# A change to a kernel

A Trainium2 kernel in raw Bass. Each change is traced through the code before it is run; then its result is given, and at the end why.

## The inputs

From the reference program:

~~~python
D_MODEL = 1024
BATCH = 1
SEQ = 1024
DEPTH = 1
DEC_BATCH = 8
DEC_SEQ = 1
PAST_LEN = 8192
PAGE_SIZE = 128
MIX_W = D_MODEL // 2
CHUNK = 128
A_GROUPS = 4
CONV_B = 3
POOL_WINDOWS = (2, 4, 8, 16)
POOL_CTX = 15
CONV_D = 31
N_BRANCH = 4
N_GROUPS_MOE = 4
EXPERTS_PER_GROUP = 8
N_EXPERTS = N_GROUPS_MOE * EXPERTS_PER_GROUP
TOP_K = 2
D_EXPERT = D_MODEL // 4
MOE_BLOCK = 128
EPS = 1e-6
D_IN = 2 * MIX_W + 3 * MIX_W + MIX_W + 2 * MIX_W + N_BRANCH * D_MODEL
SPLITS = (MIX_W, 2 * MIX_W, 3 * MIX_W, 4 * MIX_W, 5 * MIX_W, 6 * MIX_W, 7 * MIX_W, 8 * MIX_W)
kernel_name = 'hybrid_gmlp_conv_pool_conformer_hmoe_step'
~~~

The reference program's inputs, by name, type and shape:

~~~text
x_prompt: float32 [1, 1024, 1024]
x_sample: float32 [8, 1, 1024]
state_conv_b: float32 [1, 8, 2, 512]
state_pool: float32 [1, 8, 15, 512]
state_conv_d: float32 [1, 8, 30, 512]
c_prompt: float32 [1, 1024]
c_sample: float32 [8, 1024]
w_mod: float32 [1, 1024, 6144]
b_mod: float32 [1, 6144]
norm1_g: float32 [1, 1024]
norm2_g: float32 [1, 1024]
w_in: float32 [1, 1024, 8192]
a_ln_g: float32 [1, 512]
a_ln_b: float32 [1, 512]
a_ws: float32 [1, 4, 128, 128]
a_bs: float32 [1, 4, 128]
conv_b_w: float32 [1, 3, 512]
pool_w: float32 [1, 4, 128, 128]
pool_scale: float32 [1, 512]
conv_d_w: float32 [1, 31, 512]
conv_d_b: float32 [1, 512]
d_ln_g: float32 [1, 512]
d_ln_b: float32 [1, 512]
w_branch: float32 [1, 4, 512, 1024]
w_out: float32 [1, 1024, 1024]
w_rg: float32 [1, 1024, 4]
b_rg: float32 [1, 4]
w_re: float32 [1, 1024, 32]
b_re: float32 [1, 32]
w_eg: float32 [1, 32, 1024, 256]
w_eu: float32 [1, 32, 1024, 256]
w_ed: float32 [1, 32, 256, 1024]
final_g: float32 [1024]
~~~

## The kernel

This version passes the check below. Parts that the changes do not touch are left out, as marked.

~~~python
from contextlib import ExitStack
import numpy as np
import concourse.bass as bass
from concourse import mybir
F32 = mybir.dt.float32
F32R = mybir.dt.float32r
I32 = mybir.dt.int32
U32 = mybir.dt.uint32
ALU = mybir.AluOpType
ACT = mybir.ActivationFunctionType
AXX = mybir.AxisListType.X
P = 128
D = 1024
# ... lines 14 to 16 left out
T = LP + NS
NT = 3
TT = T // NT
W = 512
KW = W // P
NV = 1 + NS
CD = 31
PC = 15
EPS = 1e-6
SLAB = 2 * D
TILES = LP // P + 1
NE = 32
NG = 4
FE = 256
BLOCKS = 50
# ... lines 32 to 34 left out
YB = 6
EW = GUW + 2 * D
GLW = CD - 1 + T
SW = T + 32
MIX_PAIRS = {"D": 4, "A": 2, "B": 6, "C": 2}
N_GROUPS = 2 * (sum(MIX_PAIRS.values()) + 4 * KD)
Q0, q = {}, 0
for name_, pairs_ in (("D", 4), ("A", 2), ("gA", 8), ("B", 6), ("gB", 8), ("C", 2), ("gC", 8), ("gD", 8)):
    Q0[name_] = q
# ... lines 44 to 76 left out
        self.eng, self.sem, self.n = eng, sem, 0
# ... lines 78 to 82 left out
        self.base, self.first, self.per = self.n, first, per
        self.n = (i - first) * per + self.base
    def done(self, turns):
        self.n = self.base + turns * self.per
# ... lines 87 to 93 stand in the diff
    with ctx:
        def sem(name):
            return ctx.enter_context(nc.semaphore(name))
        def tensor(name, shape, dtype=F32, where=ctx):
            return where.enter_context(nc.sbuf_tensor(name, shape, dtype))
# ... lines 99 to 103 left out
        with ExitStack() as c3:
# ... lines 105 to 113 left out
            fg = tensor("fg", [P, D], F32, c3)
            x1 = tensor("x1", [P, YB, D], F32, c3)
            cs = tensor("cs", [P, 8], F32, c3)
# ... lines 117 to 127 left out
        y_hi, y_lo, xt, h2, turn, MK, rt, ri, r3 = area(
# ... lines 129 to 138 left out
        S = tensor("S", [P, 3 * SW])
        zeros = tensor("zeros", [P, 512])
        m, m_lo = area("area_m", KD * T, [("m", [P, KD * T], F32)], [("m_lo", [P, KD, T], F32R)])
        ps = ctx.enter_context(nc.psum_tensor("ps", [P, 8, 512], F32))
# ... lines 143 to 154 left out
        ident, ones = c("ident"), c("ones")
        cT = c("cT").rearrange("p (k v) -> p k v", k=KD)
        modT = c("modT").rearrange("p (n v) -> p n v", n=16)
        mod_rows = [S[:, at:at + 512] for at in (SW, SW + 512, 2 * SW + 512)]
        xT = G[:, 0:KD * T].rearrange("p (k t) -> p k t", k=KD)
        gl = G[:, 0:KW * GLW].rearrange("p (c t) -> p c t", c=KW)
        dc = G[:, KW * GLW:].rearrange("p (c t) -> p c t", c=KW)
# ... lines 162 to 188 left out
        def sbf(n, off=0, width=T):
            return S[:, n * SW + off:n * SW + off + width]
        def ln_row(n):
            return G[:, (n % KW) * T:(n % KW + 1) * T]
        def three(ap):
            return ap.rearrange("p (a t) -> p a t", a=NT)
        def pset(s):
            return ps[:, 3 * s:3 * s + 3, 0:TT]
# ... lines 197 to 203 left out
        mod_ready = sem("mod_ready")
        mod_turned = sem("mod_turned")
        mod_stored = sem("mod_stored")
# ... lines 207 to 223 left out
        gap_zero = sem("gap_zero")
# ... lines 225 to 227 left out
        grp = sem("grp")
        evac = [sem("evac0"), sem("evac1")]
        gate_prod = sem("gate_prod")
        gate_read = sem("gate_read")
        y_done = sem("y_done")
        y_f32 = sem("y_f32")
        pooled = sem("pooled")
        pool_prod = sem("pool_prod")
        ln_sq = sem("ln_sq")
        ln_prod = sem("ln_prod")
        ln_mean = sem("ln_mean")
        ln_in = sem("ln_in")
        ln_rstd = sem("ln_rstd")
# ... lines 241 to 271 left out
        mask_done = sem("mask_done")
        rank_prod = sem("rank_prod")
# ... lines 274 to 286 left out
        fg_in = sem("fg_in")
        g2_in = sem("g2_in")
        y1_in = [sem("y1_in%d" % j) for j in range(YB)]
        y2_in = [sem("y2_in%d" % j) for j in range(YB)]
        x1_in = [sem("x1_in%d" % j) for j in range(YB)]
# ... lines 292 to 298 stand in the diff
        x1d = nc.dram_tensor("x1_scratch", (T, D), F32).ap()
        h2d = nc.dram_tensor("h2_scratch", (T, D), F32).ap()
        yd = nc.dram_tensor("y_scratch", (BLOCKS * P, D), F32).ap()
        def tile_rows(t):
            return (t * P, P) if t < TILES - 1 else (LP, NS)
        def r(name):
            a, b = R3[name]
            return r3[:, a:b]
        def send(sp, t):
            at, n = tile_rows(t)
            sp.wait_ge(c_done, t + 1)
            sp.dma_start(O["y"][at:at + n, :], x1[0:n, t % YB, :]).then_inc(out_st[t % YB], 16)
        def load_x1(sp, t):
            at, n = tile_rows(t)
            sp.dma_start(x1[0:n, t % YB, :], x1d[at:at + n, :]).then_inc(x1_in[t % YB], 16)
# ... lines 314 to 325 left out
        def _(sp):
# ... lines 327 to 335 left out
            sp.dma_start(m[:, 0:KD * W], A["early"][:, 0:KD * W]).then_inc(wv_in, 16)
            sp.dma_start(m[:, KD * W:EARLY_LOADED], A["early"][:, KD * W:]).then_inc(early_in, 16)
            sp.dma_start(rawf, A["w_mix"][0]).then_inc(raw_in, 16)
            for j in range(8, 24):
                if j == 8:
                    sp.wait_ge(h_lo_done, KD)
                elif j == 10:
                    sp.wait_ge(wv_lo, 2)
                elif j >= 12:
                    sp.wait_ge(slab_used, j - 3)
                load_slab(j)
            sp.wait_ge(zeros_ready, 1)
            sp.dma_start(O["keep_b"], A["state_b"][:, 1:2, :]).then_inc(stored, 16)
            sp.dma_start(O["keep_p"], A["state_p"][:, 1:PC, :]).then_inc(stored, 16)
            sp.dma_start(O["keep_d"], A["state_d"][:, 1:CD - 1, :]).then_inc(stored, 16)
            pair, gpair = 0, 0
            for name in ("D", "A", "gA", "B", "gB", "C", "gC", "gD"):
                n = MIX_PAIRS.get(name, KD)
                src, at = (A["w_mix"], pair) if name in MIX_PAIRS else (A["w_gate"], gpair)
                q0 = Q0[name]
                width = src.shape[2]
                with sp.Fori(1 if name == "D" else 0, n) as i:
                    sp.wait_ge(hi_done, q0 + 2 * i)
                    sp.wait_ge(lo_done, q0 + 2 * i)
                    sp.dma_start(rawf[:, 0:width], src[bass.ds(at + i, 1)].rearrange("o p n -> (o p) n")
                                 ).then_inc(raw_in, 16)
                    if name not in MIX_PAIRS:
                        for a in range(2):
                            sp.dma_start(yd[bass.ds((i + (MIN_BLOCKS + gpair)) * P, P), a * 512:(a + 1) * 512],
                                         zeros[:, :]).then_inc(y_zero, 16)
                if name in MIX_PAIRS:
                    pair += n
                else:
                    gpair += n
                if name == "D":
                    for s in range(2):
                        sp.wait_ge(mod_ready, s + 2)
                        sp.dma_start(modd[s], mod_rows[s + 1]).then_inc(mod_stored, 16)
# ... lines 374 to 380 stand in the diff
            sp.wait_ge(tails_p, 1)
            sp.dma_start(O["tail_p"], tail_p).then_inc(stored, 16)
            def load_wo(k):
# ... lines 384 to 387 left out
            def load_x(t):
                at, n = tile_rows(t)
# ... lines 390 to 394 left out
            sp.wait_ge(grp, N_GROUPS)
            sp.wait_ge(mod_stored, 32)
# ... lines 397 to 421 left out
            sp.wait_ge(rank_prod, 1)
# ... lines 423 to 445 left out
            sp.dma_start(fg[:, :], A["final_g"]).then_inc(fg_in, 16)
# ... lines 447 to 453 left out
            for j in range(YB):
                sp.wait_ge(out_st[j], 16 * (2 if j + YB < TILES else 1))
            sp.wait_ge(stored, 16 * 7)
        @block.tensor
        def _(pe):
            pe.wait_ge(small_in, 16)
            def mod_slab(j):
                pe.wait_ge(slab_in[j if j < 8 else j % 4], 16 if j < 8 else 16 * (j // 4))
                k = j % KD
                for q in range(4):
                    mmi = pe.matmul(ps[32 * q:32 * q + 32, 7 if j // KD == 2 else 6, :], cT[:, k, :],
                                    slab[j][:, q * 512:(q + 1) * 512], start=(k == 0), stop=(k == KD - 1))
                mmi.then_inc(slab_used, 1)
            for j in range(8):
                mod_slab(j)
                if j == 3:
                    pe.wait_ge(sq_added, KD - 1)
                    for a in range(NT):
                        mmi = pe.matmul(ps[:, a, 0:TT], ones, sbf(2, a * TT, TT), start=True, stop=True)
                    mmi.then_inc(sq_prod, 1)
            pe.wait_ge(mod_ready, 1)
            for n in range(4):
                mmi = pe.transpose(ps[:, 7, n * P:(n + 1) * P], mod_rows[0][:, n * P:(n + 1) * P], ident)
            mmi.then_inc(mod_turned, 1)
            for t in range(TILES):
# ... lines 479 to 483 left out
                for k in range(KD):
# ... lines 485 to 487 left out
                    for x, (l, w) in enumerate(((h_hi, wvh), (h_hi, wvl), (h_lo, wvh))):
                        mmi = pe.matmul(ps[0:n, 3 * (t % 2), :], l[:, k, at:at + n], w[:, k, :],
                                        start=(k == 0 and x == 0), stop=(k == KD - 1 and x == 2))
                mmi.then_inc(v_prod, 1)
# ... lines 492 to 494 left out
            def group(q, s, before, rh, rl, nk):
# ... lines 496 to 498 left out
                for k in range(nk):
                    for x, (w, rr) in enumerate(((w_hi, rh), (w_hi, rl), (w_lo, rh))):
                        for a in range(NT):
                            mmi = pe.matmul(ps[:, 3 * s + a, 0:TT], w[:, s, k, :], rr[:, k, a, :],
                                            start=(k == 0 and x == 0), stop=(k == nk - 1 and x == 2))
                mmi.then_inc(grp, 1)
            def pairs_of(name, first=0):
                q0 = Q0[name]
                gates = name[0] == "g"
                with pe.Fori(first, MIX_PAIRS.get(name, KD)) as i:
                    group(q0 + 2 * i, 0, evacuated(q0) + i, h3h, h3l, KD)
                    if gates:
                        pe.wait_ge(y_done, KW * (1 + "ABCD".index(name[1])))
# ... lines 512 to 517 left out
            pe.wait_ge(mod_ready, 3)
            for g in range(KW):
# ... lines 520 to 525 left out
                pe.wait_ge(evac[s], evacuated(q))
                pe.matmul(ps[:, 3 * s, 400:400 + NS], e("vs")[0:NS, g * P:(g + 1) * P], ident[0:NS, 0:NS],
                          start=True, stop=True).then_inc(gate_prod, 1)
                group(q, s, evacuated(q), h3h, h3l, KD)
# ... lines 530 to 532 left out
            def pool_mix(ch):
                s = ch % 2
                pe.wait_ge(pooled, ch + 1)
                for a in range(NT):
                    mmi = pe.matmul(ps[:, 3 * s + a, 0:TT], poolw[:, ch, :],
# ... lines 538 to 544 stand in the diff
                    elif ch == 0:
# ... lines 546 to 561 stand in the diff
            pool_mix(3)
            pe.wait_ge(y_done, 3 * KW)
            group(Q0["gC"] + 1, 1, evacuated(Q0["gC"] + 1), yh3, yl3, KW)
            pairs_of("gC", 1)
            pairs_of("gD")
            def project(t):
                at, n = tile_rows(t)
                b = 2 * (t % 2)
                if t < 2:
                    pe.wait_ge(evac[t], evacuated(N_GROUPS - 2 + t) + 1)
                else:
                    pe.wait_ge(o_read, t - 1)
                for k in range(KD):
# ... lines 575 to 577 left out
                    for x, (l, w) in enumerate(((m_hi, wo_hi), (m_hi, wo_lo), (m_lo, wo_hi))):
                        for a in range(2):
                            mmi = pe.matmul(ps[0:n, b + a, :], l[:, k, at:at + n], w[:, k, a * 512:(a + 1) * 512],
                                            start=(k == 0 and x == 0), stop=(k == KD - 1 and x == 2))
                mmi.then_inc(o_prod, 1)
            def turn_h2(t):
# ... lines 584 to 587 left out
                for k in range(KD):
                    mmi = pe.transpose(ps[:, 4 + k // 4, (k % 4) * P:(k % 4) * P + n],
                                       h2[0:n, t % 2, k * P:(k + 1) * P], ident[0:n, 0:n])
                mmi.then_inc(h2_turned, 1)
            def logits(t):
                at, n = tile_rows(t)
                pe.wait_ge(h2T_done, t + 1)
                if t:
                    pe.wait_ge(logit_read, t)
                else:
                    pe.wait_ge(r3_in, 16)
                for k in range(KD):
# ... lines 600 to 605 stand in the diff
                if t > 1:
# ... lines 607 to 620 stand in the diff
            pe.wait_ge(hot_done, 1)
            for j in range(2 * TILES):
                mmi = pe.matmul(ps[:, 6, 0:BLOCKS], in_place[:, j, :], in_block[:, j, :],
                                start=(j == 0), stop=(j == 2 * TILES - 1))
            mmi.then_inc(table_prod, 1)
# ... lines 626 to 628 left out
            def turn(i, s, first=False):
# ... lines 630 to 633 left out
                for k in range(KD):
                    mmi = pe.transpose(ps[:, k // 4, (k % 4) * P:(k % 4 + 1) * P], xg[:, s, k * P:(k + 1) * P], ident)
                mmi.then_inc(turned, 1)
            def turn_hidden(b):
                pe.wait_ge(hm_done, b + 1)
                for f in range(2):
                    mmi = pe.transpose(ps[:, 4, f * P:(f + 1) * P], hm[:, f * P:(f + 1) * P], ident)
                mmi.then_inc(hm_turned, 1)
            def gate_up(i, s):
# ... lines 643 to 646 left out
                for k in range(KD):
                    mmi = pe.matmul(ps[:, 2 + s, :], xgT[:, s, k, :], wv[:, k, :], start=(k == 0), stop=(k == KD - 1))
                mmi.then_inc(gu_prod, 1)
            def down(b, i, s, first=False):
# ... lines 651 to 655 left out
                for a in range(2):
                    for f in range(2):
                        mmi = pe.matmul(ps[:, 5 + a, :], hmT[:, f, :], wv[:, f, a * 512:(a + 1) * 512],
                                        start=(f == 0), stop=(f == 1))
                mmi.then_inc(y_prod, 1)
# ... lines 661 to 677 left out
        def _(act):
            act.wait_ge(x_in, 16)
            act.wait_ge(small_in, 16)
            for k in range(KD):
                if k >= 2:
                    act.wait_ge(sq_added, max(1, k - 2))
                act.activation(sbf(k % 2), xT[:, k, :], ACT.Square).then_inc(sq_ready, 1)
            act.wait_ge(rstd_in, 1)
            act.activation(sbf(0), sbf(0), ACT.Sqrt).then_inc(rstd_ready, 1)
            act.wait_ge(h_f32, 1)
            act.activation(h_hi[:, :, LP:T], h_f[:, :, LP:T], ACT.Copy).then_inc(h_hi_done, 1)
            for k in range(KD):
                act.activation(h_hi[:, k, 0:LP], xT[:, k, 0:LP], ACT.Identity, bias=modT[:, k, 0:1],
                               scale=modT[:, 8 + k, 0:1]).then_inc(h_hi_done, 1)
                if k in (2, 5):
                    half = slice((k // 3) * KD * W // 2, (k // 3 + 1) * KD * W // 2)
                    act.wait_ge(wv_in, 16)
                    act.activation(y_hi[:, half], e("wv")[:, half], ACT.Copy).then_inc(wv_hi, 1)
            def split_hi(pr, s, wait=True):
                act.wait_ge(raw_in, 16 * (pr + 1))
                if wait:
                    act.wait_ge(grp, 2 * pr + s - 1)
                act.activation(w_hi[:, s, :, :].rearrange("p k n -> p (k n)"), raw[:, s, :], ACT.Copy
                               ).then_inc(hi_done, 1)
            for t in range(TILES):
# ... lines 703 to 709 left out
                act.activation(sbf(s, 0, W)[0:n], ps[0:n, 3 * s, :], ACT.Gelu_apprx_tanh,
                               accum_out=st[0:n, 4 * s:4 * s + 1]).then_inc(evac[s], 1)
                act.wait_ge(v_dve, 2 * t + 1)
                act.activation(sbf(2, 0, W)[0:n], sbf(s, 0, W)[0:n], ACT.Square,
                               accum_out=st[0:n, 4 * s + 1:4 * s + 2]).then_inc(v_act, 1)
                act.wait_ge(v_dve, 2 * t + 2)
# ... lines 716 to 731 stand in the diff
                               scale=c("ws00")[:, g:g + 1])
                act.activation(three(sbf(s)), pset(s), ACT.Gelu_apprx_tanh).then_inc(evac[s], 1)
                split_hi(q // 2 + 1, s)
            def merged_hi(j):
                act.wait_ge(m_ready, j + 1)
                act.activation(m_hi[:, bass.ds(j, 1), :].rearrange("p o t -> p (o t)"),
                               mm[:, bass.ds(j, 1), :].rearrange("p o t -> p (o t)"), ACT.Copy).then_inc(m_hi_done, 1)
            def gates(name):
                q0 = Q0[name]
                def pair(i, more=True):
                    act.wait_ge(grp, q0 + 2 * i + 1)
                    act.wait_ge(evac[1], evacuated(q0 + 1) + i)
                    act.activation(three(sbf(0)), pset(0), ACT.Sigmoid).then_inc(evac[0], 1)
                    if more:
                        split_hi(q0 // 2 + i + 1, 0)
                        act.wait_ge(grp, q0 + 2 * i + 2)
                        split_hi(q0 // 2 + i + 1, 1)
                act.wait_ge(y_done, KW * (1 + "ABCD".index(name[1])))
# ... lines 750 to 760 left out
            for j in range(3 * KW):
                q, s = Q0["B"] + j, j % 2
                act.wait_ge(grp, q + 1)
                if j % 3 == 0:
                    act.wait_ge(evac[(q - 2) % 2] if j else evac[1], evacuated(q - 2) + 1 if j else evacuated(q - 1) + 1)
                    act.activation(three(sbf(0)), pset(s), ACT.Copy).then_inc(evac[s], 1)
# ... lines 767 to 786 stand in the diff
                               scale=c("dlg")[:, ch:ch + 1]).then_inc(ln_y, 1)
            gates("gC")
            act.wait_ge(ln_y, KW)
            act.wait_ge(grp, Q0["gD"])
            for ch in range(KW):
                act.activation(yh[:, ch, :], dc[:, ch, :], ACT.Copy).then_inc(ln_y, 1)
            gates("gD")
            act.wait_ge(grp, N_GROUPS - 1)
            for k in range(KD):
# ... lines 796 to 798 left out
                act.activation(wo_hi[:, k, :], wo_raw[k % 3], ACT.Copy).then_inc(wo_hi_done, 1)
            def normalise(t):
                n, s = tile_rows(t)[1], t % 2
                act.wait_ge(x1_done, t + 1)
                act.activation(sq[0:n, :], xt[0:n, s, :], ACT.Square, accum_out=rt[0:n, 140:141]).then_inc(x1_sq, 1)
                act.wait_ge(x1_var, t + 1)
                act.activation(rt[0:n, 141:142], rt[0:n, 141:142], ACT.Sqrt).then_inc(x1_rstd, 1)
# ... lines 806 to 837 left out
            def silu(b, s, used=True):
# ... lines 839 to 841 left out
                act.activation(sg[:, :], ps[:, 2 + s, 0:FE], ACT.Silu).then_inc(silu_done, 1)
            def store(b, s):
                act.wait_ge(y_copied, b + 1)
                act.dma_start(yd[bass.ds(b * P, P), :], yb[:, s, :]).then_inc(y_out[s], 16)
# ... lines 846 to 860 left out
            def scale_y1(t):
                n, j = tile_rows(t)[1], t % YB
                act.wait_ge(y1_in[j], 16 * (t // YB + 1))
                act.activation(y12[0:n, j, 0, :], y12[0:n, j, 0, :], ACT.Copy, scale=wts[0:n, 0, t:t + 1]
                               ).then_inc(y1_scaled, 1)
            scale_y1(0)
            for t in range(TILES + 1):
                if t + 1 < TILES:
                    scale_y1(t + 1)
                if t < TILES:
                    n, j = tile_rows(t)[1], t % YB
                    act.wait_ge(c_sq_in, t + 1)
                    act.activation(y12[0:n, j, 0, :], x1[0:n, j, :], ACT.Square, accum_out=cs[0:n, 2 * (t % 2):2 * (t % 2) + 1]
                                   ).then_inc(c_sq, 1)
                if t:
# ... lines 876 to 881 stand in the diff
            pool.wait_ge(early_in, 16)
            pool.affine_select(out=aws, in_=aws, compare_op=ALU.is_ge, fill=0.0, base=0,
                               pattern=[[0, KW], [1, P]], channel_multiplier=-1).then_inc(masked, 1)
            for a in range(2):
                half = slice(a * KD * W // 2, (a + 1) * KD * W // 2)
# ... lines 887 to 889 left out
            def split_lo(pr, s, wait=True):
                pool.wait_ge(raw_in, 16 * (pr + 1))
                pool.wait_ge(hi_done, 2 * pr + s + 1)
                if wait:
                    pool.wait_ge(grp, 2 * pr + s - 1)
# ... lines 895 to 897 left out
            pool.wait_ge(mod_ready, 3)
# ... lines 899 to 912 left out
            def gather(i, s, used=True):
# ... lines 914 to 916 left out
                pool.tensor_copy(idx[:, s:s + 1], table[:, bass.ds(b, 1)]).then_inc(idx_done, 1)
                pool.wait_ge(idx_done, b + 1)
                pool.sem_inc(gathers, 1)
                pool.indirect_dma_start(
                    xg[:, s, :], None, h2d, bass.IndirectOffsetOnAxis(ap=idx[:, s:s + 1].bitcast(U32), axis=0)
# ... lines 922 to 926 left out
                with pool.If(i < rest + 1):
                    gather(i, 1)
                    gather(i + 1, 0)
# ... lines 930 to 936 stand in the diff
                for ch, got in enumerate((y1_in, y2_in)):
                    j = ch * TILES + t
                    pool.indirect_dma_start(
# ... lines 940 to 945 stand in the diff
            link = steps.link
            SUB, ADD, MUL = ALU.subtract, ALU.add, ALU.mult
            tt, ts, stt, cp = dve.tensor_tensor, dve.tensor_scalar, dve.scalar_tensor_tensor, dve.tensor_copy
            for k in range(1, KD):
# ... lines 950 to 952 left out
                tt(sbf(2), sbf(0 if k == 1 else 2), sbf(k % 2), ADD).then_inc(sq_added, 1)
            dve.wait_ge(sq_prod, 1)
            ts(three(sbf(0)), pset(0), 1.0 / D, EPS, MUL, ADD).then_inc(evac[0], 1)
            dve.wait_ge(evac[0], 1)
            dve.reciprocal(sbf(0), sbf(0)).then_inc(rstd_in, 1)
            dve.wait_ge(rstd_ready, 1)
            for k in range(KD):
                tt(xT[:, k, :], xT[:, k, :], sbf(0), MUL).then_inc(scaled, 1)
            def modulation(s, scale):
# ... lines 962 to 965 left out
                dve.engine_nop().then_inc(mod_ready, 1)
# ... lines 967 to 977 left out
            for k in range(KD):
                hk = h_f[:, k, :]
                ts(hk[:, 0:LP], xT[:, k, 0:LP], modT[:, 8 + k, 0:1], modT[:, k, 0:1], MUL, ADD).then_inc(h_f32, 1)
                dve.wait_ge(h_f32, k + 2)
                dve.wait_ge(h_hi_done, k + 2)
                tt(h_lo[:, k, :], hk, h_hi[:, k, :].bitcast(F32), SUB).then_inc(h_lo_done, 1)
            dve.wait_ge(early_in, 16)
            for t in range(TILES):
# ... lines 986 to 989 left out
                ts(v, v, w[:, 3:4], None, ADD).then_inc(v_dve, 1)
                dve.wait_ge(v_act, 2 * t + 1)
                link(ts(w[:, 2:3], w[:, 1:2], 1.0 / W, EPS, MUL, ADD))
                dve.reciprocal(w[:, 2:3], w[:, 2:3]).then_inc(v_dve, 1)
                dve.wait_ge(v_act, 2 * t + 2)
                link(stt(v, v, w[:, 2:3], e("alg")[0:n], MUL, MUL))
# ... lines 996 to 1002 left out
            for ch in range(KW):
                scr = sbf(2, 0, NS * (CD - 1)).rearrange("p (b l) -> p b l", b=NS)
                link(tt(scr, st_d[:, ch], cdw[:, ch, 0:CD - 1].unsqueeze(1).to_broadcast([P, NS, CD - 1]), MUL))
                link(dve.tensor_reduce(dsums[:, ch, :], scr, AXX, ADD))
# ... lines 1007 to 1016 stand in the diff
            for g in range(KW):
                q, s = Q0["A"] + g, g % 2
                dve.wait_ge(gate_prod, g + 1)
                if g:
                    dve.wait_ge(y_done, g)
                tt(sbf(2, 0, LP).rearrange("p (a n t) -> p a n t", a=2, n=4), ps[:, 6:8, :].rearrange("p a (n t) -> p a n t", n=4),
                   abs_[:, g, :].unsqueeze(1).unsqueeze(1).to_broadcast([P, 2, 4, P]), ADD).then_inc(gate_read, 1)
                dve.wait_ge(gate_read, g + 1)
                dve.wait_ge(evac[s], evacuated(q) + 1)
                link(tt(sbf(2, 0, LP), sbf(2, 0, LP), sbf(s, 0, LP), MUL))
                link(tt(sbf(2, LP, NS), smp[:, s, :], sbf(s, LP, NS), MUL))
                split_y(g, sbf(2))
            dve.wait_ge(y_done, KW)
            def tap(ch, l):
                x = gl[:, ch, :]
                link(stt(dc[:, ch, 0:LP], gl[:, ch, bass.ds(l, LP)], cdw[:, ch, bass.ds(l, 1)], dc[:, ch, 0:LP],
# ... lines 1033 to 1037 left out
            def merge(name, i, j):
                q0 = Q0[name]
                dve.wait_ge(grp, q0 + 2 * i + 2)
                dve.wait_ge(evac[0], evacuated(q0) + i + 1)
                mj = mm[:, bass.ds(j, 1), :].rearrange("p o t -> p (o t)")
                if name == "gA":
                    tt(three(mj), pset(1), three(sbf(0)), MUL).then_inc(evac[1], 1)
                else:
                    tt(three(sbf(1)), pset(1), three(sbf(0)), MUL).then_inc(evac[1], 1)
                    dve.wait_ge(evac[1], evacuated(q0 + 1) + i + 1)
                    if name == "gD":
                        tt(mj, mj, sbf(1), ADD).then_inc(m_ready, 1)
# ... lines 1050 to 1052 left out
            def merged_lo(j):
                dve.wait_ge(m_hi_done, j + 1)
                one = lambda ap: ap[:, bass.ds(j, 1), :].rearrange("p o t -> p (o t)")
                tt(one(m_lo), one(mm), one(m_hi).bitcast(F32), SUB).then_inc(m_lo_done, 1)
# ... lines 1057 to 1080 left out
            for ch in range(KW):
                q = Q0["B"] + 3 * ch
                cx, o = sbf(1, 0, T + 2), sbf(2)
                dve.wait_ge(grp, q + 2)
                dve.wait_ge(evac[q % 2], evacuated(q) + 1)
                s = (q + 1) % 2
                tt(three(cx[:, 2:]), pset(s), three(sbf(0)), MUL).then_inc(evac[s], 1)
                dve.wait_ge(evac[s], evacuated(q + 1) + 1)
                if ch:
                    dve.wait_ge(y_done, KW + ch)
                link(ts(o[:, 0:LP], cx[:, 0:LP], cbw[:, 0, ch:ch + 1], None, MUL))
                link(ts(o[:, LP:T], st_b[:, ch, :, 0], cbw[:, 0, ch:ch + 1], None, MUL))
                link(stt(o[:, 0:LP], cx[:, 1:LP + 1], cbw[:, 1, ch:ch + 1], o[:, 0:LP], MUL, ADD))
                link(stt(o[:, LP:T], st_b[:, ch, :, 1], cbw[:, 1, ch:ch + 1], o[:, LP:T], MUL, ADD))
                link(stt(o, cx[:, 2:], cbw[:, 2, ch:ch + 1], o, MUL, ADD))
                link(cp(tail_b[:, ch, :], cx[:, LP:LP + 10]))
                s = (q + 2) % 2
                dve.wait_ge(grp, q + 3)
                tt(three(o), pset(s), three(o), MUL).then_inc(evac[s], 1)
                dve.wait_ge(evac[s], evacuated(q + 2) + 1)
                split_y(ch, o)
            dve.wait_ge(y_done, 2 * KW)
            dve.engine_nop().then_inc(tails_b, 1)
# ... lines 1104 to 1119 stand in the diff
                x0 = sbf(0, 0, PC + T)
                dve.wait_ge(evac[s], evacuated(q) + 1)
                if ch:
                    dve.wait_ge(y_done, 2 * KW + ch)
                src, width = x0, 1
                for d in range(ch + 1):
                    dst = sbf(1 + d % 2, 0, PC + T)
# ... lines 1127 to 1129 left out
                p = sbf(pooled_in(ch), 0, PC + T)
                link(stt(p[:, PC:X], src[:, PC:X], 1.0 / width, x0[:, PC:X], MUL, SUB))
                link(tt(p[:, PC:2 * PC], src[:, PC:2 * PC], inv[:, ch, :], MUL))
                link(tt(p[:, PC:2 * PC], p[:, PC:2 * PC], x0[:, PC:2 * PC], SUB))
# ... lines 1134 to 1144 stand in the diff
            dve.wait_ge(ln_rstd, 2)
            for ch in range(KW):
                tt(dc[:, ch, :], dc[:, ch, :], ln_row(1), MUL).then_inc(ln_norm, 1)
            gates("gC")
            for ch in range(KW):
                dve.wait_ge(ln_y, KW + ch + 1)
                tt(yl[:, ch, :], dc[:, ch, :], yh[:, ch, :].bitcast(F32), SUB).then_inc(y_done, 1)
            gates("gD")
            for k in range(1, KD, 2):
                dve.wait_ge(wo_hi_done, k + 1)
                tt(wo_lo[:, k, :], wo_raw[k % 3], wo_hi[:, k, :].bitcast(F32), SUB).then_inc(wo_lo_done[1], 1)
            dve.wait_ge(rows_in, 16 * 3)
            dve.wait_ge(r3_in, 16)
            M1, M2, MS = (MK[:, j, :].rearrange("p (t e) -> p t e", t=TILES) for j in range(3))
# ... lines 1159 to 1162 left out
            def residual(t):
# ... lines 1164 to 1172 left out
                tt(two(h2[0:n, s, :]), ps[0:n, 2 * s:2 * s + 2, :], two(R[0:n, 0, :]), MUL).then_inc(o_read, 1)
# ... lines 1174 to 1179 left out
                dve.reciprocal(z[:, 141:142], z[:, 141:142]).then_inc(x1_var, 1)
# ... lines 1181 to 1183 left out
            def route(t):
# ... lines 1185 to 1188 left out
                tt(z[:, 0:36], ps[0:n, 6, 0:36], r("br")[0:n], ADD).then_inc(logit_read, 1)
# ... lines 1190 to 1194 left out
                ts(z[:, 142:143], z[:, 48:49], -1.0, None, MUL).then_inc(gexp_in, 1)
# ... lines 1196 to 1201 left out
                tt(z[:, 144:145], z[:, 105:106], z[:, 104:105], SUB).then_inc(eexp_in, 1)
# ... lines 1203 to 1206 left out
                tt(MS[0:n, t, :], M1[0:n, t, :], M2[0:n, t, :], ADD).then_inc(mask_done, 1)
# ... lines 1208 to 1217 left out
            dve.wait_ge(rank_prod, 1)
# ... lines 1219 to 1230 left out
            ts(rt[:, BE:BE + 1], rt[:, BE:BE + 1], float(NE - 1), None, ALU.min).then_inc(expert_in, 1)
# ... lines 1232 to 1235 left out
            cp(block_e[:, 0:BLOCKS], ps[:, 5, 0:BLOCKS]).then_inc(blocks_done, 1)
# ... lines 1237 to 1260 left out
            cp(table[:, :], ps[:, 6, 0:BLOCKS]).then_inc(table_done, 1)
# ... lines 1262 to 1264 left out
            def hidden(b, s):
                dve.wait_ge(silu_done, b + 1)
                tt(hm[:, :], ps[:, 2 + s, FE:2 * FE], sg[:, :], MUL).then_inc(hm_done, 1)
            def hidden_columns(b):
                dve.wait_ge(hm_turned, b + 1)
                cp(hmT[:, :, :].rearrange("p f n -> p (f n)"), ps[:, 4, 0:2 * P]).then_inc(hmT_done, 1)
            def copy_y(b, i, s, used=True):
# ... lines 1272 to 1274 left out
                cp(two(yb[:, s, :]), ps[:, 5:7, :]).then_inc(y_copied, 1)
# ... lines 1276 to 1290 left out
                    hidden_columns(2 * i)
                    hidden(2 * i + 1, 1)
                    copy_y(2 * i, i, 0)
# ... lines 1294 to 1300 stand in the diff
                dve.wait_ge(y1_scaled, t + 1)
                dve.wait_ge(y2_in[j], 16 * (t // YB + 1))
                link(stt(b_, b_, wts[0:n, 1, t:t + 1], a, MUL, ADD))
                link(tt(b_, b_, g2r[0:n, 0 if t < TILES - 1 else 1, :], MUL))
# ... lines 1305 to 1318 stand in the diff
                if t:
                    last_norm(t - 1)
def kernel(**inputs):
# ... lines 1322 to 1349 left out
    small = fill(COLS, LOADED, dict(
        ident=eye, ones=np.ones((P, P), f), cT=cT, cbw=np.moveaxis(chan(a["conv_b_w"][0], KW), 2, 1), cdw=chan(a["conv_d_w"][0], KW),
# ... lines 1352 to 1354 left out
    early = fill(ECOLS, EARLY_LOADED, dict(
        wv=kmaj(a["w_in"][0][:, W:2 * W]), st_d=chan(a["state_conv_d"][0], KW), st_p=chan(a["state_pool"][0], KW),
        alg=rep(a["a_ln_g"][0]), alb=rep(a["a_ln_b"][0]), aws=ws.transpose(2, 0, 1), abs=rep(a["a_bs"][0])))
    w_in = kmaj(a["w_in"][0])
    def cols(first, n=P):
        return w_in[:, :, first:first + n].reshape(P, -1)
# ... lines 1361 to 1367 stand in the diff
    order += [pin + ch * P for ch in range(KW)]
    w_mix = np.stack([cols(o) for o in order]).reshape(-1, 2, P, KD * P).transpose(0, 2, 1, 3).reshape(-1, P, 2 * KD * P)
    w_gate = np.stack([np.concatenate([cols(8 * W + br * D + j * P), kmaj(a["w_branch"][0, br][:, j * P:(j + 1) * P]
                                                                     ).reshape(P, -1)], axis=1)
                       for br in range(4) for j in range(KD)])
    gu = np.concatenate([a["w_eg"][0], a["w_eu"][0]], axis=2).reshape(NE, KD, P, 2 * FE).transpose(0, 2, 1, 3)
    dn = a["w_ed"][0].reshape(NE, 2, P, D).transpose(0, 2, 1, 3)
    routing = np.zeros((P, R3W), f)
    routing[:, slice(*R3["tri"])] = np.triu(np.ones((P, P), f), 1)
    routing[:, slice(*R3["iota"])] = np.arange(NE)
# ... lines 1378 to 1408 left out
~~~

## The check

Each version is built for the chip and then run in the instruction-level simulator with its race detector on. The run must end, and the outputs must be finite and agree with the reference within bounds. A version can fail by a data race, a semaphore race, a deadlock, NaN or inf, wrong values, a read of memory that it has not written, or a refusal by the build. The simulator fills memory that was never written with NaN and refuses most reads of bytes that still belong to an earlier tile.

## Change 1, to the kernel above

~~~diff
--- before.py
+++ after.py
@@ -87,7 +87,9 @@
 def evacuated(q):
     n = (6 if q % 2 == 0 else 4) + q // 2
     if q >= Q0["C"]:
-        n += 1 + min(2, (q - Q0["C"]) // 2)
+        n += min(2, (q - Q0["C"]) // 2)
+        if q % 2:
+            n += min(2, (q - Q0["C"] + 1) // 2)
     return n
 def build(nc, A, O):
     ctx = ExitStack()
@@ -292,7 +294,7 @@
         y1_scaled = sem("y1_scaled")
         c_sq_in, c_sq = sem("c_sq_in"), sem("c_sq")
         c_var, c_rstd = sem("c_var"), sem("c_rstd")
-        c_done = sem("c_done")
+        c_normed, c_done = sem("c_normed"), sem("c_done")
         out_st = [sem("out_st%d" % j) for j in range(YB)]
         y12 = we[:, :, :].rearrange("p a n -> p (a n)").rearrange("p (t c n) -> p t c n", t=YB, c=2)
         modd = nc.dram_tensor("mod_scratch", (2, P, 512), F32).ap()
@@ -374,7 +376,7 @@
                     sp.wait_ge(v_done, TILES)
                     sp.dma_start(O["v_s"], e("vs")[0:NS, :]).then_inc(stored, 16)
                 if name == "gA":
-                    sp.wait_ge(evac[0], evacuated(8))
+                    sp.wait_ge(evac[1], evacuated(9))
                     sp.dma_start(O["tail_d"], gl[:, :, LP:LP + CD - 1 + NS]).then_inc(stored, 16)
             sp.wait_ge(tails_b, 1)
             sp.dma_start(O["tail_b"], tail_b).then_inc(stored, 16)
@@ -538,7 +540,7 @@
                                     sbf(pooled_in(ch), PC + a * TT, TT), start=True, stop=True)
                 mmi.then_inc(pool_prod, 1)
             def ln_sums(which):
-                pe.wait_ge(evac[which], evacuated(Q0["C"] + which) - 1)
+                pe.wait_ge(evac[1], evacuated(Q0["C"] + 1 + 2 * which) - 1)
                 for ch in range(KW):
                     if which == 1:
                         pe.wait_ge(ln_sq, ch + 1)
@@ -546,16 +548,17 @@
                         pe.wait_ge(ln_in, 1)
                     for a in range(NT):
                         rhs = dc[:, ch, a * TT:(a + 1) * TT] if which == 0 else ln_row(ch + 1)[:, a * TT:(a + 1) * TT]
-                        mmi = pe.matmul(ps[:, 3 * which + a, 0:TT], ones, rhs, start=(ch == 0), stop=(ch == KW - 1))
+                        mmi = pe.matmul(ps[:, 3 + a, 0:TT], ones, rhs, start=(ch == 0), stop=(ch == KW - 1))
                     mmi.then_inc(ln_prod, 1)
             for ch in range(KW):
                 q = Q0["C"] + ch
-                if ch < 2:
-                    ln_sums(ch)
+                if ch == 1:
+                    ln_sums(0)
                 if ch == 2:
                     pool_mix(0)
                 if ch == 3:
                     pool_mix(1)
+                    ln_sums(1)
                 group(q, ch % 2, evacuated(q), h3h, h3l, KD)
             pool_mix(2)
             group(Q0["gC"], 0, evacuated(Q0["gC"]), h3h, h3l, KD)
@@ -600,6 +603,13 @@
                     mmi = pe.matmul(ps[0:n, 6, 0:36], h2T[:, k, 0:n], r("wr").rearrange("p (k n) -> p k n", k=KD)[:, k, :],
                                     start=(k == 0), stop=(k == KD - 1))
                 mmi.then_inc(logit_prod, 1)
+            MS = MK[:, 2, :].rearrange("p (t e) -> p t e", t=TILES)
+            def ranks(t):
+                pe.wait_ge(mask_done, min(t + 1, TILES))
+                for u in range(min(t + 1, TILES)):
+                    mmi = pe.matmul(ps[:, 7, t * NE:(t + 1) * NE], r("tri") if u == t else ones, MS[:, u, :],
+                                    start=(u == 0), stop=(u == min(t, TILES - 1)))
+                return mmi
             for t in range(TILES + 2):
                 if t < TILES:
                     project(t)
@@ -607,14 +617,10 @@
                     logits(t - 2)
                 if 0 < t <= TILES:
                     turn_h2(t - 1)
-            pe.wait_ge(mask_done, TILES)
-            MS = MK[:, 2, :].rearrange("p (t e) -> p t e", t=TILES)
-            for t in range(TILES + 1):
-                for u in range(min(t + 1, TILES)):
-                    last = u == min(t, TILES - 1)
-                    mmi = pe.matmul(ps[:, 7, t * NE:(t + 1) * NE], r("tri") if u == t else ones, MS[:, u, :],
-                                    start=(u == 0), stop=last)
-            mmi.then_inc(rank_prod, 1)
+                if t > 2:
+                    ranks(t - 3)
+            ranks(TILES - 1)
+            ranks(TILES).then_inc(rank_prod, 1)
             pe.wait_ge(expert_in, 1)
             pe.matmul(ps[:, 5, 0:BLOCKS], rt[:, BE:BE + 1].to_broadcast([P, P]), ident[:, 0:BLOCKS], start=True, stop=True
                       ).then_inc(expert_prod, 1)
@@ -716,16 +722,16 @@
                 act.activation(st[0:n, 4 * s + 2:4 * s + 3], st[0:n, 4 * s + 2:4 * s + 3], ACT.Sqrt).then_inc(v_act, 1)
             act.wait_ge(v_done, TILES)
             with act.Fori(0, 4) as i:
+                act.wait_ge(grp, 2 * i + 1)
+                act.wait_ge(evac[1], evacuated(1) + i)
+                act.activation(three(sbf(0)), pset(0), ACT.Sigmoid).then_inc(evac[0], 1)
                 split_hi(i + 1, 0)
-                act.wait_ge(grp, 2 * i + 2)
-                act.wait_ge(evac[0], evacuated(0) + i)
-                act.activation(three(sbf(0)), pset(1), ACT.Sigmoid).then_inc(evac[1], 1)
                 split_hi(i + 1, 1)
             for g in range(KW):
                 q, s = Q0["A"] + g, g % 2
                 act.wait_ge(grp, q + 1)
                 if g < 2:
-                    act.wait_ge(evac[0], evacuated(6) + 1)
+                    act.wait_ge(evac[1], evacuated(7) + 1)
                 else:
                     act.wait_ge(y_done, g - 1)
                 act.activation(smp[:, s, :], ps[:, 3 * s, 400:400 + NS], ACT.Identity, bias=c("bs00")[:, g:g + 1],
@@ -767,20 +773,20 @@
                 split_hi(q // 2 + 1, s)
             gates("gB")
             for ch in range(KW):
-                act.wait_ge(ln_mean, ch + 1)
-                act.activation(ln_row(ch + 1), dc[:, ch, :], ACT.Square).then_inc(ln_sq, 1)
-            for ch in range(KW):
                 q, s = Q0["C"] + ch, ch % 2
-                if ch == 1:
-                    act.wait_ge(ln_rstd, 1)
-                    act.activation(ln_row(1), ln_row(1), ACT.Sqrt).then_inc(ln_rstd, 1)
                 act.wait_ge(grp, q + 1)
                 if ch:
-                    act.wait_ge(y_done, 2 * KW + ch)
+                    act.wait_ge(pooled, ch)
                 else:
                     act.wait_ge(gap_zero, 1)
                 act.activation(three(sbf(0, PC)), pset(s), ACT.Copy).then_inc(evac[s], 1)
                 split_hi(q // 2 + 1, s)
+                if ch == 1:
+                    for j in range(KW):
+                        act.wait_ge(ln_mean, j + 1)
+                        act.activation(ln_row(j + 1), dc[:, j, :], ACT.Square).then_inc(ln_sq, 1)
+            act.wait_ge(ln_rstd, 1)
+            act.activation(ln_row(1), ln_row(1), ACT.Sqrt).then_inc(ln_rstd, 1)
             for ch in range(KW):
                 act.wait_ge(ln_norm, ch + 1)
                 act.activation(dc[:, ch, :], dc[:, ch, :], ACT.Silu, bias=c("dlb")[:, ch:ch + 1],
@@ -876,6 +882,9 @@
                     n, v = tile_rows(t - 1)[1], 2 * ((t - 1) % 2) + 1
                     act.wait_ge(c_var, t)
                     act.activation(cs[0:n, v:v + 1], cs[0:n, v:v + 1], ACT.Sqrt).then_inc(c_rstd, 1)
+                    act.wait_ge(c_rstd, t)
+                    x = x1[0:n, (t - 1) % YB, :]
+                    act.activation(x, x, ACT.Copy, scale=cs[0:n, v:v + 1]).then_inc(c_normed, 1)
         @block.gpsimd
         def _(pool):
             pool.memset(zeros[:, :], 0.0).then_inc(zeros_ready, 1)
@@ -930,7 +939,7 @@
             pool.wait_ge(y_out[0], 16 * rest + 16)
             pool.wait_ge(y_out[1], 16 * rest + 16)
             pool.sem_inc(gathers, 1)
-            for t in range(TILES):
+            def gather_y(t):
                 n, s = tile_rows(t)[1], t % YB
                 if t >= YB:
                     pool.wait_ge(c_done, t - YB + 1)
@@ -940,6 +949,15 @@
                         y12[0:n, s, ch, :], None, yd,
                         bass.IndirectOffsetOnAxis(ap=slots[0:n, j:j + 1].bitcast(U32), axis=0)
                     ).then_inc(got[s], 16)
+            for t in range(YB):
+                gather_y(t)
+            pool.wait_ge(fg_in, 16)
+            for t in range(TILES):
+                n, x = tile_rows(t)[1], x1[0:tile_rows(t)[1], t % YB, :]
+                pool.wait_ge(c_normed, t + 1)
+                pool.tensor_tensor(x, x, fg[0:n, :], ALU.mult).then_inc(c_done, 1)
+                if t + YB < TILES:
+                    gather_y(t + YB)
         @block.vector
         def _(dve):
             steps = Steps(dve, dve_step)
@@ -1007,10 +1025,11 @@
                 link(dve.tensor_reduce(psums[:, ch, :], st_p[:, ch, :, PC + 1 - 2 ** (ch + 1):PC], AXX, ADD))
             link(dve.memset(gl[:, :, 0:CD - 1], 0.0))
             with dve.Fori(0, 4) as i:
-                dve.wait_ge(evac[1], evacuated(1) + 1 + i)
-                tt(three(gl[:, bass.ds(i, 1), CD - 1:].rearrange("p o t -> p (o t)")), pset(0), three(sbf(0)), MUL
-                   ).then_inc(evac[0], 1)
-            dve.wait_ge(evac[0], evacuated(8))
+                dve.wait_ge(evac[0], evacuated(0) + 1 + i)
+                dve.wait_ge(grp, 2 * i + 2)
+                tt(three(gl[:, bass.ds(i, 1), CD - 1:].rearrange("p o t -> p (o t)")), pset(1), three(sbf(0)), MUL
+                   ).then_inc(evac[1], 1)
+            dve.wait_ge(evac[1], evacuated(9))
             def split_y(ch, src):
                 link(cp(yh[:, ch, :], src))
                 tt(yl[:, ch, :], src, yh[:, ch, :].bitcast(F32), SUB).then_inc(y_done, 1)
@@ -1104,16 +1123,9 @@
             gates("gB", (2, 3))
             dve.wait_ge(stored, 16 * 5)
             dve.engine_nop().then_inc(ln_in, 1)
+            dve.memset(sbf(0, 0, PC), 0.0).then_inc(gap_zero, 1)
             dve.wait_ge(ln_prod, KW)
-            ts(three(ln_row(0)), pset(0), 1.0 / W, None, MUL).then_inc(evac[0], 1)
-            dve.wait_ge(evac[0], evacuated(Q0["C"]))
-            for ch in range(KW):
-                tt(dc[:, ch, :], dc[:, ch, :], ln_row(0), SUB).then_inc(ln_mean, 1)
-            dve.wait_ge(ln_prod, 2 * KW)
-            ts(three(ln_row(1)), pset(1), 1.0 / W, EPS, MUL, ADD).then_inc(evac[1], 1)
-            dve.wait_ge(evac[1], evacuated(Q0["C"] + 1))
-            dve.reciprocal(ln_row(1), ln_row(1)).then_inc(ln_rstd, 1)
-            dve.memset(sbf(0, 0, PC), 0.0).then_inc(gap_zero, 1)
+            ts(three(ln_row(0)), pset(1), 1.0 / W, None, MUL).then_inc(evac[1], 1)
             X = PC + LP
             for ch in range(KW):
                 q, s = Q0["C"] + ch, ch % 2
@@ -1134,11 +1146,20 @@
                 link(tt(p[:, X:X + NS], psums[:, ch, :], x0[:, X:X + NS], ADD))
                 link(cp(tail_p[:, ch, :], x0[:, LP:LP + PC + NS]))
                 stt(p[:, X:X + NS], p[:, X:X + NS], 1.0 / width, x0[:, X:X + NS], MUL, SUB).then_inc(pooled, 1)
+                if ch == 0:
+                    dve.wait_ge(evac[1], evacuated(Q0["C"] + 1))
+                    for j in range(KW):
+                        tt(dc[:, j, :], dc[:, j, :], ln_row(0), SUB).then_inc(ln_mean, 1)
                 dve.wait_ge(pool_prod, ch + 1)
                 o = sbf(3 - pooled_in(ch))
                 ts(three(o), pset(s), c("pscale")[:, ch:ch + 1], None, MUL).then_inc(evac[s], 1)
-                dve.wait_ge(evac[s], evacuated(q) + 2)
+                dve.wait_ge(evac[s], evacuated(q + 2) - (1 if ch == 1 else 0))
                 split_y(ch, o)
+                if ch == 1:
+                    dve.wait_ge(ln_prod, 2 * KW)
+                    ts(three(ln_row(1)), pset(1), 1.0 / W, EPS, MUL, ADD).then_inc(evac[1], 1)
+                    dve.wait_ge(evac[1], evacuated(q + 2))
+                    dve.reciprocal(ln_row(1), ln_row(1)).then_inc(ln_rstd, 1)
             dve.wait_ge(y_done, 3 * KW)
             dve.engine_nop().then_inc(tails_p, 1)
             dve.wait_ge(ln_mean, KW)
@@ -1294,7 +1315,6 @@
             hidden_columns(2 * rest + 1)
             copy_y(2 * rest + 1, rest, 1)
             dve.wait_ge(g2_in, 32)
-            dve.wait_ge(fg_in, 16)
             def combine(t):
                 n, j = tile_rows(t)[1], t % YB
                 a, b_, x = y12[0:n, j, 0, :], y12[0:n, j, 1, :], x1[0:n, j, :]
@@ -1305,14 +1325,12 @@
                 dve.wait_ge(x1_in[j], 16 * (t // YB + 1))
                 tt(x, x, b_, ADD).then_inc(c_sq_in, 1)
             def last_norm(t):
-                n, x = tile_rows(t)[1], x1[0:tile_rows(t)[1], t % YB, :]
+                n = tile_rows(t)[1]
                 total, rstd = (cs[0:n, 2 * (t % 2) + a:2 * (t % 2) + a + 1] for a in range(2))
                 dve.wait_ge(c_sq_in, t + 1)
                 dve.wait_ge(c_sq, t + 1)
                 link(ts(rstd, total, 1.0 / D, EPS, MUL, ADD))
                 dve.reciprocal(rstd, rstd).then_inc(c_var, 1)
-                dve.wait_ge(c_rstd, t + 1)
-                stt(x, x, rstd, fg[0:n, :], MUL, MUL).then_inc(c_done, 1)
             for t in range(TILES + 1):
                 if t < TILES:
                     combine(t)
@@ -1361,7 +1379,7 @@
     u, gb, gc, xin, pin, ga, gg = (x_ * W for x_ in (0, 2, 3, 4, 5, 6, 7))
     order = []
     for ch in range(KW):
-        order += [ga + ch * P, gg + ch * P]
+        order += [gg + ch * P, ga + ch * P]
     order += [u + ch * P for ch in range(KW)]
     for ch in range(KW):
         order += [gc + ch * P, xin + ch * P, gb + ch * P]
~~~

### Trace

1. The diff by hunk:
- `evacuated`: new counts for q >= Q0["C"].
- `c_normed`: new semaphore.
- SP `tail_d` store: waits on `evac[1]` instead of `evac[0]`.
- PE `ln_sums`: both sums in banks 3-5, new waits, and calls at ch 1 and ch 3.
- PE `ranks`: the bank 7 matmuls spread over the projection loop.
- ACT D stage: sigmoid on `pset(0)`, releasing `evac[0]`; the A stage waits on `evac[1]`.
- ACT C stage: squares after ch 1, `pooled` replaces `y_done`, Sqrt after the loop.
- ACT end: scales `x1` by rstd. Pool: multiplies by `fg` and raises `c_done`; gathers are split.
- DVE: D products from `pset(1)`, LN steps moved into the pool loop, last multiply removed.
- Host: `ga`/`gg` order swapped.

2. Group numbers. D starts at 0, A 8, gA 12, B 28, gB 40, C 56, gC 60, gD 76, and N_GROUPS is 92. The new function gives 56→34, 57→33, 58→36, 59→36, 60→38, 61→38. Before C, `evac[0]` ends at evacuated(54)+1 = 34 and `evac[1]` at evacuated(55)+1 = 32.

3. C increments by hand.
- Set 1: mean `ts` makes 33, ACT copy ch 1 makes 34, pool output 35, variance `ts` 36, copy ch 3 37, output 38.
- Set 0: copy ch 0 makes 35, output 36, copy ch 2 37, output 38.

Group 57 waits for 33, 58 for 36, 59 for 36, 60 for 38, 61 for 38, so each follows the last reader of its banks. The DVE wait `evacuated(q + 2) - (1 if ch == 1 else 0)` gives 36, 35, 38, 38, which are the outputs' own counts. `ln_sums(0)` waits for 32 and `ln_sums(1)` for 35. At the end, evacuated(90)+1 = 54 and evacuated(91)+1 = 54, equal to 38 + 16 on each semaphore, so `project` agrees.

4. Can the C stage deadlock? PE runs group 56, sums 0, group 57, pool_mix 0, group 58, pool_mix 1, sums 1, group 59. DVE raises `ln_in` and `gap_zero`, then waits `ln_prod` 4, which sums 0 supplies. ACT copies ch 0 on grp 57, DVE raises `pooled` 1, centres `dc`, and waits for pool_mix 0. That needs group 57, released by 33, with weights split during gB. ACT's ch 1 copy needs `pooled` 1; its squares need `ln_mean` 1..4, raised in DVE's ch 0. Sums 1 therefore gets `ln_sq`, DVE receives `ln_prod` 8 and writes 36, and group 59 runs. ACT splits weights at ch 0 and ch 1 before the squares, so groups 58 and 59 have theirs. No cycle appears.

5. Is `pooled` enough before ACT overwrites `sbf(0, PC)`? The readers of `x0` end with `stt(p[:, X:X + NS], ... x0[...]).then_inc(pooled, 1)`, the others being linked. The output `o = sbf(3 - pooled_in(ch))` lies in another slab, read from PSUM. The gap's 15 zeros are not covered by the copy, which begins at PC. The early `memset` follows gB's last reads of `sbf(0)` on DVE itself, and the copy waits `gap_zero`.

6. LN rows. `ln_row(4)` is `ln_row(0)`, which DVE reads for all four subtractions. ACT's last square writes it after `act.wait_ge(ln_mean, j + 1)` with j = 3, so the last reader is done. DVE reads `ln_row(0)` after `evac[1]` reaches 33, the `ts` increment itself; ACT's 34 needs group 57, which waits for 33, so no other increment can satisfy that wait early. Centring overwrites `dc` after `ln_prod` 4. DVE rewrites `ln_row(1)` after `ln_prod` 8, when every matmul reading it has ended. The reciprocal waits for 36, and ACT's Sqrt waits for `ln_rstd` 1.

7. D stage. The host now puts `gg` first, so group 2i is the gate and 2i+1 the value; sigmoid moves to `pset(0)`, keeping the same product. Trip 0: ACT waits grp 1 and `evac[1]` 4, then makes `evac[0]` 7; DVE waits 7 and grp 2, then makes `evac[1]` 5. Trip 3 ends at 10 and 8. ACT's wait 4+i protects `sbf(0)` from the preceding product's read. evacuated(8) = 10 and evacuated(9) = 8 match. A's `evacuated(7) + 1` = 8 means the last `sbf(0)` read is done. SP's `tail_d` wait of 8 is the last `gl` write; ACT's A copies cannot raise `evac[1]` before then.

8. Ranks in bank 7. Projection uses banks 0-3, `turn_h2` 4-5, logits 6, so no printed reader or other writer meets bank 7 before `rank_prod`. Each `start=True` clears has_written over the bank, but the Trainium skill's PSUM page says only bits are cleared, not data, and each 32-column sum is finished before the next begins. Ten sums use 320 of 512 columns. `ranks(t)` reads tiles 0..t and waits `mask_done` t+1; `ranks(8)` waits 9, and `tri` is covered by `r3_in` in `logits(0)`.

9. Can the earlier mask wait block PE? At t = 3, `logits(1)` already waits `logit_read` 1, raised inside `route(0)`, before `ranks(0)` waits for that route's mask. So DVE had to reach that route without later PE work. The remainder of `route` and the ACT exponents are left out; they involve DVE and ACT, and no printed line gives them a later PE need.

10. Final norm. ACT waits its own `c_rstd` t before using `cs` as a `[P,1]` scale; an `ACT.Copy` with that operand appears already in `scale_y1`. Can DVE's `last_norm(t)` overwrite rstd slot t%2 while ACT scales tile t-2? It waits `c_sq` t+1, issued after that scaling on ACT; the PSUM page calls ScalarE's queue strict FIFO, so its completion follows. The total slot is guarded by ACT's earlier `c_var` wait.

11. Pool. `tensor_tensor` has SBUF fp32 operands, legal for GpSimd, and `fg` is covered by `pool.wait_ge(fg_in, 16)`, replacing DVE's removed wait. It follows `c_normed`, and SP sends after `c_done`. Gathers 0..5 go first; gather 6 waits `c_done` 1. `y12` slot reuse is safe because `c_normed` follows both DVE's `c_sq_in` and ACT's scratch write. ACT needs tile 6 at its turn 5, while tile 0 is scaled at turn 1, so the chain progresses through the last trip, 8.

12. Weighing: the riskiest new access is the shared set 1 for LN sums and pooling, closed by the 33/35/36 counts and `ln_prod`. Some surrounding lines are left out, chiefly the route loop. No printed line leads to a failure, so the forecast is a pass.

Verdict before the run: it passes the check (chance of passing: 86 in 100).

### Result

The version failed with a data race.

~~~text
RaceCondition: Single-core race (core 0)
WRITE(S) without proper synchronization with prior op READ(S) that updates mod_stored to 32, but this WRITE only waited on mod_stored >= 0. The prior op is SDMA packets on HWDGE queue of SP (qSPDynamicHW) engines 0,1,2,3,4,5,6,7,8,9,10,11,12,13,14,15 (#37 on engine 0).
Prior Instruction I-119 :  SP DMACopy wait:S[mod_ready]>=3 out=[dt.float32@mod_scratch_set+65536:[[512, 128], [1, 512]]] in=[dt.float32@S_set+2640:[[3192, 128], [1, 512]]] queue=qSPDynamicHW mode=Copy oob_is_err=True cce_op=AluOpType.bypass single_packet=False ant_dge_precooked=True  update:S[mod_stored]+=16
Current Instruction I-4700 : DVE TensorTensor wait:S[gate_prod]>=1 out=[dt.float32@S_set+2128:[[3192, 128], [1, 1024]]] in=[dt.float32@ps_set+3072:[[4096, 128], [1, 1024]], dt.float32@m_set+7072:[[8256, 128], [0, 2], [0, 4], [1, 128]]] op=AluOpType.add  update:S[gate_read]++1
~~~

## Trying a fix

DVE's first A-stage `tt` writes S columns 2128 to 3151. `mod_rows[2]`, columns 2640 to 3151, is still the source of SP's second `modd` store, whose completion makes `mod_stored` 32; the write waits for none of it. The kernel had an indirect order: SP loads raw pair 4 after both stores on the same rings, so `raw_in` 80 followed their reads. ACT's trip 3 ran `split_hi(i + 1, 0)`, which needs 80, before the sigmoid on which DVE's last D product waited. The change puts that sigmoid ahead of `split_hi`, and `gate_prod` 1 precedes group 8. DVE needs its own completion wait, which keeps the new sigmoid order. The other stored row, columns 1576 to 2087, is next overwritten by ACT at g = 1, after grp 10; group 9 needs pair 4.

~~~diff
--- before.py
+++ after.py
@@ -1031,4 +1031,5 @@
                    ).then_inc(evac[1], 1)
             dve.wait_ge(evac[1], evacuated(9))
+            dve.wait_ge(mod_stored, 32)
             def split_y(ch, src):
                 link(cp(yh[:, ch, :], src))
~~~

The two stores add 16 each, so 32 means that both reads have ended before the slab is overwritten. SP reaches them after the loads of pairs 1 to 3 and `mod_ready` 3, none of which needs DVE's A stage, so no cycle arises. No printed line lowers `mod_stored`, and SP's own later wait for 32 still holds. The remaining risk is a second fault hidden behind this one, in the C stage or the final norm, where left-out lines take part. Chance of passing: 85 in 100.

The patched version passed the check.

The run confirms that DVE's wait for `mod_stored` 32 is enough; the patched version was not run on a chip. It cures the fault, since the write now follows both stores, and the new sigmoid order stays. A DVE wait for `hi_done` 9 would restore the old path through ACT; no run tested that.

## Why change 1 failed

The deciding rule is on the Trainium skill's DMA page: a completion increment lands after every earlier write of that SDMA engine. With 16 engines for each 128-partition copy, the full count of the later load proved the stores done, and so protected these lines before the change. That the checker credits this is inferred from the pass. A chip is exposed too: a late store would save overwritten modulation; whether timing ever exposes it was not run.

The trace in hindsight. Step 7 went wrong. It said "sigmoid moves to `pset(0)`, keeping the same product" and checked counts, `sbf(0)` and `gl`, assuming that the sigmoid's place relative to `split_hi(i + 1, 0)` carried no order. The diff shows the split moving from before the sigmoid to after it, and `split_hi` begins with `act.wait_ge(raw_in, 16 * (pr + 1))`. No step visited the A-stage write to `sbf(2, 0, LP)`, nor asked who still read those bytes. The printed `mod_rows = [S[:, at:at + 512] for at in (SW, SW + 512, 2 * SW + 512)]` and the `modd` stores on SP, with SP's the one printed wait on `mod_stored`, would have shown it.

Step 12 is false too where it says "No printed line leads to a failure": the store, the moved wait and the overwriting `tt` are all printed. The recounted `evac` numbers in steps 2, 3 and 7 hold.

To carry over. When instructions are reordered on one engine, list every wait that moves past a signalling instruction and find which later writes on other engines relied on it. Include DMA reads of aliased scratch covered only by a later load's completion on the same queue.
